# Moving the second RMS norm's row scale past the feed-forward block, with a rotated contraction order in the last w_out product

A Trainium2 kernel in Tile, reviewed for correctness before it was run.

## The reference

~~~python
import jax, jax.numpy as jnp
from jax import lax
import numpy as np
D_MODEL = 2048
BATCH = 1
SEQ = 512
DEPTH = 1
CHUNK = 64
Q_BLOCK = 128
SB_HEADS = 8
SB_HEAD_DIM = 128
SB_WIDTH = SB_HEADS * SB_HEAD_DIM
SGU_GROUPS = 8
SGU_GROUP_DIM = 128
SGU_WIDTH = SGU_GROUPS * SGU_GROUP_DIM
SGU_LEN = 128
D_FF = 4 * D_MODEL
IN_COLS = 3 * SB_WIDTH + 2 * SGU_WIDTH + 2 * D_MODEL
EPS = 1e-6
kernel_name = "hybrid_stickbreak_sgu_block"
def rms_norm(x, g):
    xf = x.astype(jnp.float32)
    y = xf * lax.rsqrt(jnp.mean(xf * xf, axis=-1, keepdims=True) + EPS)
    return (y * g.astype(jnp.float32)).astype(x.dtype)
def layer_norm(x, g, b):
    xf = x.astype(jnp.float32)
    mu = jnp.mean(xf, axis=-1, keepdims=True)
    xc = xf - mu
    y = xc * lax.rsqrt(jnp.mean(xc * xc, axis=-1, keepdims=True) + EPS)
    return (y * g.astype(jnp.float32) + b.astype(jnp.float32)).astype(x.dtype)
def stick_breaking_attention(q, k, v):
    seq = q.shape[2]
    scale = SB_HEAD_DIM ** -0.5
    outs = []
    for blk in range(seq // Q_BLOCK):
        q0 = blk * Q_BLOCK
        kend = q0 + Q_BLOCK
        qb = q[:, :, q0:kend].astype(jnp.float32)
        kb = k[:, :, :kend].astype(jnp.float32)
        vb = v[:, :, :kend]
        z = jnp.einsum('bhtd,bhsd->bhts', qb, kb) * scale
        t_idx = q0 + jnp.arange(Q_BLOCK)[:, None]
        s_idx = jnp.arange(kend)[None, :]
        past = s_idx < t_idx
        log_keep = jnp.where(past, jax.nn.log_sigmoid(-z), 0.0)
        tail = lax.cumsum(log_keep, axis=3, reverse=True) - log_keep
        log_a = jax.nn.log_sigmoid(z) + tail
        a = jnp.where(past, jnp.exp(log_a), 0.0)
        outs.append(jnp.einsum('bhts,bhsd->bhtd', a.astype(v.dtype), vb))
    return jnp.concatenate(outs, axis=2)
def spatial_gating(u, v, ln_g, ln_b, w_s, b_s):
    bsz, seq, _ = v.shape
    v = layer_norm(v, ln_g, ln_b)
    vc = v.reshape(bsz, seq // SGU_LEN, SGU_LEN, SGU_GROUPS, SGU_GROUP_DIM)
    pos = jnp.arange(SGU_LEN)
    mask = (pos[None, :] // CHUNK) <= (pos[:, None] // CHUNK)
    w = jnp.where(mask[None], w_s, jnp.zeros_like(w_s))
    mixed = jnp.einsum('gij,bcjgd->bcigd', w, vc) + b_s.T[:, :, None]
    return u * mixed.reshape(bsz, seq, SGU_WIDTH)
def setup_inputs(seed: int = 0) -> dict:
    key = jax.random.key(seed)
    ks = jax.random.split(key, 16)
    f32 = jnp.float32
    nrm = lambda k, shape, s: jax.random.normal(k, shape, f32) * s
    return {
        "x": nrm(ks[0], (BATCH, SEQ, D_MODEL), 1.0),
        "g_mix": 1.0 + nrm(ks[1], (DEPTH, D_MODEL), 0.05),
        "w_in": nrm(ks[2], (DEPTH, D_MODEL, IN_COLS), D_MODEL ** -0.5),
        "g_q": 1.0 + nrm(ks[3], (DEPTH, SB_HEADS, SB_HEAD_DIM), 0.05),
        "g_k": 1.0 + nrm(ks[4], (DEPTH, SB_HEADS, SB_HEAD_DIM), 0.05),
        "sgu_ln_g": 1.0 + nrm(ks[5], (DEPTH, SGU_WIDTH), 0.05),
        "sgu_ln_b": nrm(ks[6], (DEPTH, SGU_WIDTH), 0.02),
        "w_spatial": nrm(ks[7], (DEPTH, SGU_GROUPS, SGU_LEN, SGU_LEN), SGU_LEN ** -0.5),
        "b_spatial": 1.0 + nrm(ks[8], (DEPTH, SGU_GROUPS, SGU_LEN), 0.05),
        "w_oa": nrm(ks[9], (DEPTH, SB_WIDTH, D_MODEL), SB_WIDTH ** -0.5),
        "w_ob": nrm(ks[10], (DEPTH, SGU_WIDTH, D_MODEL), SGU_WIDTH ** -0.5),
        "w_out": nrm(ks[11], (DEPTH, D_MODEL, D_MODEL), D_MODEL ** -0.5),
        "g_ff": 1.0 + nrm(ks[12], (DEPTH, D_MODEL), 0.05),
        "w_ff1": nrm(ks[13], (DEPTH, D_MODEL, D_FF), D_MODEL ** -0.5),
        "w_ff2": nrm(ks[14], (DEPTH, D_FF, D_MODEL), D_FF ** -0.5),
    }
def reference(x, g_mix, w_in, g_q, g_k, sgu_ln_g, sgu_ln_b, w_spatial, b_spatial,
              w_oa, w_ob, w_out, g_ff, w_ff1, w_ff2):
    bsz, seq, _ = x.shape
    splits = [SB_WIDTH, 2 * SB_WIDTH, 3 * SB_WIDTH,
              3 * SB_WIDTH + SGU_WIDTH, 3 * SB_WIDTH + 2 * SGU_WIDTH,
              3 * SB_WIDTH + 2 * SGU_WIDTH + D_MODEL]
    for l in range(DEPTH):
        h = rms_norm(x, g_mix[l])
        proj = h @ w_in[l]
        q, k, v_sb, u, v_sg, gate_a, gate_b = jnp.split(proj, splits, axis=-1)
        q = rms_norm(q.reshape(bsz, seq, SB_HEADS, SB_HEAD_DIM), g_q[l])
        k = rms_norm(k.reshape(bsz, seq, SB_HEADS, SB_HEAD_DIM), g_k[l])
        v_sb = v_sb.reshape(bsz, seq, SB_HEADS, SB_HEAD_DIM)
        o = stick_breaking_attention(q.transpose(0, 2, 1, 3), k.transpose(0, 2, 1, 3),
                                     v_sb.transpose(0, 2, 1, 3))
        y_a = o.transpose(0, 2, 1, 3).reshape(bsz, seq, SB_WIDTH) @ w_oa[l]
        u = jax.nn.gelu(u, approximate=False)
        v_sg = jax.nn.gelu(v_sg, approximate=False)
        s = spatial_gating(u, v_sg, sgu_ln_g[l], sgu_ln_b[l], w_spatial[l], b_spatial[l])
        y_b = s @ w_ob[l]
        merged = jax.nn.sigmoid(gate_a) * y_a + jax.nn.sigmoid(gate_b) * y_b
        x = x + merged @ w_out[l]
        h2 = rms_norm(x, g_ff[l])
        x = x + jnp.square(jax.nn.relu(h2 @ w_ff1[l])) @ w_ff2[l]
    return x
_drawn_inputs = setup_inputs
def setup_inputs(seed=0):
    import zlib
    import numpy as np
    out = dict(_drawn_inputs(seed))
    spreads = {}
    factors = {'g_q': 7.947, 'g_k': 7.617, 'sgu_ln_g': 3.799, 'sgu_ln_b': 8.0, 'b_spatial': 3.626}
    for name, (base, spread) in spreads.items():
        noise = np.random.default_rng([zlib.crc32(name.encode()), seed]).standard_normal(out[name].shape)
        drawn = base * np.exp(spread * noise) if base else spread * noise
        out[name] = __import__('jax').numpy.asarray(drawn.astype(out[name].dtype))
    for name, factor in factors.items():
        out[name] = (out[name] * factor).astype(out[name].dtype)
    return out
~~~

## The kernel before

This version passed the check below.

~~~python
import collections
from contextlib import ExitStack, nullcontext
from itertools import zip_longest
import concourse.bass as bass
import concourse.tile as tile
from concourse import mybir
from concourse.masks import make_identity
from concourse._compat import with_exitstack
F32 = mybir.dt.float32
F32R = mybir.dt.float32r
AF = mybir.ActivationFunctionType
ALU = mybir.AluOpType
AX = mybir.AxisListType
P = 128
D = 2048
S = 512
NTB = S // P
KT = D // P
HEADS = 8
SBW = 1024
SGW = 1024
GROUPS = 8
DFF = 4 * D
EPS = 1e-6
CK = 2
W = 512
SLOTS = 64
LONG = 12
RAWH = 3
@with_exitstack
def tile_hybrid_layer(ctx: ExitStack, tc: tile.TileContext, x, g_mix, w_in, g_q, g_k, ln_g, ln_b,
                      w_sp, b_sp, w_oa, w_ob, w_out, g_ff, w_ff1, w_ff2, out):
    nc = tc.nc
    const = ctx.enter_context(tc.tile_pool(name="const", bufs=1))
    wpool = ctx.enter_context(tc.tile_pool(name="wpool", bufs=3))
    small = ctx.enter_context(tc.tile_pool(name="small", bufs=8))
    slots = ctx.enter_context(tc.tile_pool(name="slots", bufs=SLOTS))
    dram = ctx.enter_context(tc.tile_pool(name="dram", bufs=1, space=bass.MemoryType.DRAM))
    raws = ctx.enter_context(tc.tile_pool(name="raws", bufs=6))
    first = ExitStack()
    long = first.enter_context(tc.tile_pool(name="long", bufs=LONG))
    ps_acc = ctx.enter_context(tc.tile_pool(name="ps_acc", bufs=5, space=bass.MemoryType.PSUM))
    ps_aux = ctx.enter_context(tc.tile_pool(name="ps_aux", bufs=3, space=bass.MemoryType.PSUM))
    def slot(name, dt=F32, pool=slots):
        return pool.tile([P, 512], dt, name=name, tag="slot")
    def acc(name):
        return ps_acc.tile([P, 512], F32, name=name, tag="acc")
    def aux(name):
        return ps_aux.tile([P, 512], F32, name=name, tag="aux")
    def tiny(n, name):
        return small.tile([P, n], F32, name=name, tag=f"tiny{n}")
    def f32(ap):
        return ap.bitcast(F32)
    def mm3(o, lh, rh, start, stop, **kw):
        nc.tensor.matmul(o, lhsT=lh[0], rhs=rh[0], start=start, stop=False, **kw)
        nc.tensor.matmul(o, lhsT=lh[0], rhs=rh[1], start=False, stop=False, **kw)
        nc.tensor.matmul(o, lhsT=lh[1], rhs=rh[0], start=False, stop=stop, **kw)
    state = {"load": None, "raw": raws}
    behind = collections.deque()
    def step():
        if behind:
            behind.popleft()()
    def flush():
        while behind:
            step()
    def weight(wap, kt, c0, w=W):
        ck = CK * W // w
        raw = state["raw"].tile([P, ck, w], F32, name="w_raw", tag="w_raw")
        state["load"] = nc.sync.dma_start(
            out=raw, in_=wap[kt * P:(kt + ck) * P, c0:c0 + w].rearrange("(k p) c -> p k c", p=P))
        hi = wpool.tile([P, ck, w], F32R, name="w_hi", tag="w_piece", bufs=6)
        nc.scalar.copy(out=hi, in_=raw)
        lo = wpool.tile([P, ck, w], F32R, name="w_lo", tag="w_piece", bufs=6)
        nc.vector.tensor_tensor(out=lo, in0=raw, in1=f32(hi), op=ALU.subtract)
        return hi, lo
    def split(src, name, scale=None, pool=slots):
        hi, lo = slot(name + "_hi", F32R, pool), slot(name + "_lo", F32R, pool)
        split_to(hi, lo, src, scale)
        return hi, lo
    def split_to(hi, lo, src, scale=None):
        if scale is None:
            nc.scalar.copy(out=hi, in_=src)
            state["lo"] = nc.vector.tensor_tensor(out=lo, in0=src, in1=f32(hi), op=ALU.subtract)
        else:
            nc.scalar.activation(out=hi, in_=src, func=AF.Copy, scale=scale)
            nc.vector.scalar_tensor_tensor(out=lo, in0=src, scalar=scale, in1=f32(hi),
                                           op0=ALU.mult, op1=ALU.subtract)
    early = []
    def by_token(wap, c0, lhs, nk, evac, name):
        o = [acc(name) for _ in range(NTB)]
        for kt in range(0, nk, CK):
            hi, lo = early.pop() if early else weight(wap, kt, c0)
            for tb in range(NTB):
                for k in range(CK):
                    a = [part[:, tb * P:(tb + 1) * P] for part in lhs(kt + k)]
                    mm3(o[tb], a, (hi[:, k, :], lo[:, k, :]), kt + k == 0, kt + k == nk - 1)
            step()
        for tb in range(NTB):
            evac(tb, o[tb])
    def by_column(wap, c0, rhs, nk, evac, name, w=W):
        o = [acc(name) for _ in range(w // P)]
        ck = CK * W // w
        for kt in range(0, nk, ck):
            hi, lo = weight(wap, kt, c0, w)
            for c in range(w // P):
                for k in range(ck):
                    a = [part[:, k, c * P:(c + 1) * P] for part in (hi, lo)]
                    mm3(o[c], a, rhs(kt + k), kt + k == 0, kt + k == nk - 1)
            for _ in range(ck // CK):
                step()
        for c in range(w // P):
            evac(c, o[c])
    HS = S // 2
    NAMES = ("y11", "y21", "m7", "m6", "y22", "m4", "m5")
    BANK = {"y11": (0, True), "y21": (1, True), "m7": (2, True), "m6": (0, False), "y22": (3, True),
            "m4": (2, False), "m5": (0, False)}
    TREE = ("y11", "m7", "m6", "y21", "m5", "m4", "y22")
    def piece(name):
        return wpool.tile([P, CK * W], F32R, name=name, tag="w_piece", bufs=6)
    class Sums:
        def __init__(self, blocks, tiles, loaded=True):
            self.blocks, self.loaded = blocks, loaded
            self.w11, self.w12, self.w21, self.w22, self.a, self.c = tiles
            self.take = {"y11": self.w11, "y21": self.w12, "m7": self.a, "m6": self.c, "y22": self.w12,
                         "m4": self.w22, "m5": self.w21}
        def loads(self):
            for t, hc in ((self.w11, (0, 0)), (self.w12, (1, 0)), (self.w21, (0, 1)), (self.w22, (1, 1))):
                state["load"] = nc.sync.dma_start(out=t, in_=self.blocks[hc])
                yield
        def parts(self, name):
            if name == "m7":
                nc.vector.tensor_tensor(out=self.a, in0=self.w11, in1=self.w21, op=ALU.add)
                if self.loaded:
                    nc.gpsimd.dma_start(out=self.w21, in_=self.blocks[1, 1], accum_op=ALU.add)
            if name == "m6":
                nc.vector.tensor_tensor(out=self.c, in0=self.a, in1=self.w22, op=ALU.add)
            if name == "y22":
                nc.vector.tensor_tensor(out=self.w12, in0=self.c, in1=self.w12, op=ALU.add)
            if name == "m5" and not self.loaded:
                nc.vector.tensor_tensor(out=self.w21, in0=self.w21, in1=self.w22, op=ALU.add)
            src = self.take[name]
            hi, lo = piece("w_hi"), piece("w_lo")
            like = "p (k c) -> p k c"
            hi, lo = (t.rearrange(like, k=src.shape[1]) for t in (hi, lo))
            split_to(hi, lo, src)
            return hi, lo
    def strassen_columns(wap, c0, rhs, forks, evac, loaded=True):
        KH = KT // 2
        blocks = {(h, c): wap[:, c0 + c * P:c0 + (c + 1) * P].rearrange("(k h p) c -> h p k c", p=P, h=2)[h]
                  for h in range(2) for c in range(2)}
        w = Sums(blocks, [state["raw"].tile([P, KH, P], F32, name="w_raw", tag="w_raw") for _ in range(6)],
                 loaded)
        collections.deque(w.loads(), 0)
        trunk, side = acc("q"), acc("q")
        for name in TREE:
            hi, lo = w.parts(name)
            o = side[:, :HS] if name == "m7" else forks[name] if name in forks else trunk
            for k in range(KH):
                y = rhs[name][k]
                new, last = name in ("y11", "m7") and k == 0, k == KH - 1
                if name == "m7":
                    mm3(o, (hi[:, k, :], lo[:, k, :]), sides(y), new, last, skip_group_check=True)
                else:
                    nc.tensor.matmul(o, lhsT=hi[:, k, :], rhs=y, start=new, stop=False,
                                     skip_group_check=True)
                    nc.tensor.matmul(o[:, :HS], lhsT=lo[:, k, :], rhs=y[:, :HS], start=False, stop=last,
                                     skip_group_check=True)
            after = {"y11": "y21", "m6": "m4", "m5": "y22"}.get(name)
            if after:
                nc.scalar.copy(out=forks[after], in_=trunk)
            if name in ("y21", "m5", "m4", "y22"):
                evac(name, o, side[:, :HS])
            step()
    def strassen_tokens(wap, r0, c0, lhs, evac, between, loaded=True, after=None, last=False):
        KQ = 2
        ws = []
        for i in range(2):
            rows = wap[r0 + i * 2 * KQ * P:r0 + (i + 1) * 2 * KQ * P, :]
            blocks = {(h, c): rows[:, c0 + c * W:c0 + (c + 1) * W].rearrange("(k h p) c -> h p k c", p=P, h=2)[h]
                      for h in range(2) for c in range(2)}
            pool = (state["raw"], state["more"])[i]
            ws.append(Sums(blocks, [pool.tile([P, KQ, W], F32, name="w_raw", tag="w_raw") for _ in range(6)],
                           loaded))
        collections.deque(zip(*[w.loads() for w in ws]), 0)
        banks = {}
        for name in NAMES:
            b, new = BANK[name]
            if new:
                banks[b] = [(aux if b in (1, 3) else acc)("q") for _ in range(2)]
            factors = []
            turns = [(i, t) for i in range(2) for t in range(2)]
            if last and name == NAMES[-1]:
                turns.sort(key=lambda it: it[1])
            for i, t in turns:
                if i == len(factors):
                    with tc.issue_after(after.ins) if after and name == "m7" else nullcontext():
                        factors.append(ws[i].parts(name))
                hi, lo = factors[i]
                for k in range(KQ):
                    y = [part[:, t * P:(t + 1) * P] for part in lhs[name][i * KQ + k]]
                    mm3(banks[b][t], y, (hi[:, k, :], lo[:, k, :]), new and i == 0 and k == 0,
                        i == 1 and k == KQ - 1, skip_group_check=True)
            for t in range(2):
                evac(name, t, banks[b][t])
            between(name)
            step()
    warm = const.tile([P, 1], F32, name="warm")
    nc.gpsimd.memset(warm, 0.0)
    nc.scalar.activation(out=warm, in_=warm, func=AF.Sigmoid)
    ident = const.tile([P, P], F32, name="ident")
    make_identity(nc, ident)
    ones = const.tile([P, P], F32, name="ones")
    nc.gpsimd.memset(ones, 1.0)
    past = const.tile([P, P], F32, name="past")
    nc.gpsimd.memset(past, 1.0)
    nc.gpsimd.affine_select(out=past, in_=past, compare_op=ALU.is_gt, fill=0.0, base=0,
                            pattern=[[-1, P]], channel_multiplier=1)
    later = const.tile([P, P], F32, name="later")
    nc.gpsimd.memset(later, 0.0)
    nc.gpsimd.affine_select(out=later, in_=later, compare_op=ALU.is_gt,
                            fill=1.0, base=0, pattern=[[-1, P]], channel_multiplier=1)
    mhalf = const.tile([P, 4], F32, name="mhalf")
    nc.gpsimd.memset(mhalf, -0.5)
    def rsqrt(ms, n, name):
        r = tiny(n, name)
        nc.gpsimd.tensor_tensor(out=r, in0=ms, in1=mhalf[:, :n], op=ALU.pow)
        return r
    gm = const.tile([16, P], F32, name="gm")
    nc.sync.dma_start(out=gm, in_=g_mix.rearrange("o (k p) -> (o k) p", p=P))
    gains = const.tile([32, P], F32, name="gains")
    gT = const.tile([P, 16], F32, name="gT")
    gT2 = const.tile([P, 32], F32, name="gT2")
    def turn_gains(src, dst):
        n = src.shape[0]
        gp = aux("gp")
        nc.tensor.transpose(out=gp[:, :n], in_=src, identity=ident[:n, :n])
        nc.vector.tensor_copy(out=dst, in_=gp[:, :n])
    def load_gains():
        nc.sync.dma_start(out=gains[0:16, :], in_=g_ff.rearrange("o (k p) -> (o k) p", p=P))
        nc.sync.dma_start(out=gains[16:24, :], in_=g_q[0])
        nc.sync.dma_start(out=gains[24:32, :], in_=g_k[0])
    ss = const.tile([P, NTB, 7], F32, name="ss")
    rstd = const.tile([P, NTB], F32, name="rstd")
    rstd_b = const.tile([P, S], F32, name="rstd_b")
    xq = {}
    hT = []
    def load_xk(kt):
        t = slot("xk")
        nc.sync.dma_start(out=t.rearrange("p (b c) -> p b c", b=NTB),
                          in_=x[:, kt * P:(kt + 1) * P].rearrange("(b p) c -> p b c", p=P))
        for tb in range(NTB):
            xq[tb, kt] = t[:, tb * P:(tb + 1) * P]
        xq[kt] = t
    def load_x(q):
        for tb in range(NTB):
            t = slot("xq")
            nc.sync.dma_start(out=t, in_=x[tb * P:(tb + 1) * P, q * 512:(q + 1) * 512])
            for c in range(4):
                xq[tb, 4 * q + c] = t[:, c * P:(c + 1) * P]
            xq["r", tb, q] = t
    def squares(q):
        if q == 0:
            for kt in range(4):
                sq = slot("sq")
                nc.scalar.activation(out=sq, in_=xq[kt], func=AF.Square)
                nc.vector.tensor_reduce(out=ss[:, :, kt:kt + 1], in_=sq.rearrange("p (b c) -> p b c", b=NTB),
                                        axis=AX.X, op=ALU.add)
        else:
            for tb in range(NTB):
                sq = slot("sq")
                nc.scalar.activation(out=sq, in_=xq["r", tb, q], func=AF.Square,
                                     accum_out=ss[:, tb, 3 + q:4 + q])
    def hT_of(k):
        if k == len(hT):
            t = aux("xT")
            for tb in range(NTB):
                nc.tensor.transpose(out=t[:, tb * P:(tb + 1) * P], in_=xq[tb, k], identity=ident)
            if LONG // 2 <= k < LONG // 2 + RAWH:
                both = raws.tile([P, 2, W], F32R, name="hT_both", tag="w_raw")
                parts = both[:, 0, :], both[:, 1, :]
                split_to(*parts, t, gT[:, k:k + 1])
            else:
                parts = split(t, "hT", gT[:, k:k + 1], long if k < LONG // 2 else slots)
            hT.append(parts)
        return hT[k]
    def scale_of_x():
        ms = tiny(4, "ms")
        nc.vector.tensor_reduce(out=ms, in_=ss, axis=AX.X, op=ALU.add)
        nc.vector.tensor_scalar(out=ms, in0=ms, scalar1=1.0 / D, scalar2=EPS, op0=ALU.mult, op1=ALU.add)
        nc.gpsimd.tensor_tensor(out=rstd, in0=ms, in1=mhalf, op=ALU.pow)
    def along(r, r_b):
        rp = aux("rp")
        for tb in range(NTB):
            dg = slot("dg")
            nc.vector.tensor_scalar(out=dg[:, :P], in0=ident, scalar1=r[:, tb:tb + 1], scalar2=None,
                                    op0=ALU.mult)
            nc.tensor.matmul(rp[:, tb * P:(tb + 1) * P], lhsT=ones, rhs=dg[:, :P], start=True, stop=True)
        nc.vector.tensor_copy(out=r_b, in_=rp)
    load_xk(0)
    turn_gains(gm, gT)
    load_xk(1)
    early.append(weight(w_in[0], 0, 0))
    load_xk(2)
    load_xk(3)
    behind.extend([lambda: load_x(1), lambda: load_x(2), lambda: (load_x(3), squares(0), load_gains()),
                   lambda: squares(1), lambda: squares(2), lambda: squares(3), scale_of_x,
                   lambda: turn_gains(gains, gT2),
                   lambda: along(rstd, rstd_b)])
    win = w_in[0]
    oT = [None] * HEADS
    scale = float(P) ** -0.5
    def heads_of(c0, g0, half, name):
        n, parts = [], []
        def evac(tb, o):
            raw = slot(name + "_raw")
            nc.scalar.activation(out=raw, in_=o, func=AF.Copy, scale=rstd[:, tb:tb + 1])
            sq = slot("sq")
            nc.gpsimd.tensor_tensor(out=sq, in0=raw, in1=raw, op=ALU.mult)
            m = tiny(4, "m")
            nc.vector.tensor_reduce(out=m, in_=sq.rearrange("p (h d) -> p h d", d=P), axis=AX.X,
                                    op=ALU.add)
            nc.vector.tensor_scalar(out=m, in0=m, scalar1=1.0 / P, scalar2=EPS, op0=ALU.mult,
                                    op1=ALU.add)
            r = rsqrt(m, 4, "r")
            raw3 = raw.rearrange("p (h d) -> p h d", d=P)
            nc.vector.tensor_tensor(out=raw3, in0=raw3, in1=r.unsqueeze(2).to_broadcast([P, 4, P]),
                                    op=ALU.mult)
            n.append(raw)
        by_token(win, c0 + half * W, hT_of, KT, evac, name)
        def head(h):
            t = aux(name + "T")
            for tb in range(NTB):
                nc.tensor.transpose(out=t[:, tb * P:(tb + 1) * P], in_=n[tb][:, h * P:(h + 1) * P],
                                    identity=ident)
            g = g0 + half * 4 + h
            parts.append(split(t, name + "T", gT2[:, g:g + 1]))
        behind.extend([lambda h=h: head(h) for h in range(4)])
        return parts
    def attention(half, qT, kT, v):
        a, aT = {}, {}
        def weights(h):
            room = {0: ("a", 384), 1: ("b", 0), 2: ("a", 0), 3: ("c", 0)}
            beta = {k: slot("beta") for k in "abc"}
            for tb in (3, 2, 1, 0):
                n = (tb + 1) * P
                key, c = room[tb]
                z = aux("z")
                mm3(z[:, :n], [q[:, tb * P:n] for q in qT[h]], [k[:, :n] for k in kT[h]], True, True)
                b = beta[key][:, c:c + n]
                keep = slot("keep")
                nc.scalar.activation(out=keep[:, :n], in_=z[:, :n], func=AF.Sigmoid, scale=-scale)
                nc.scalar.activation(out=b, in_=z[:, :n], func=AF.Sigmoid, scale=scale)
                nc.vector.tensor_tensor(out=keep[:, n - P:n], in0=keep[:, n - P:n], in1=later, op=ALU.max)
                rest = slot("rest")
                nc.vector.tensor_tensor_scan(out=rest[:, :n][:, ::-1], data0=keep[:, :n][:, ::-1],
                                             data1=keep[:, :n][:, ::-1], initial=1.0,
                                             op0=ALU.mult, op1=ALU.min)
                nc.gpsimd.tensor_tensor(out=b[:, n - P:], in0=b[:, n - P:], in1=past, op=ALU.mult)
                nc.vector.tensor_tensor(out=b[:, :n - 1], in0=b[:, :n - 1], in1=rest[:, 1:n], op=ALU.mult)
                a[h, tb] = b
        def turn(h):
            hi = {k: slot("aT_hi", F32R) for k in "abc"}
            lo = {k: slot("aT_lo", F32R) for k in "abc"}
            for sb in range(NTB):
                t = aux("aT")
                for tb in range(sb, NTB):
                    nc.tensor.transpose(out=t[:, tb * P:(tb + 1) * P],
                                        in_=a[h, tb][:, sb * P:(sb + 1) * P], identity=ident)
                key, c = {0: ("a", 0), 1: ("b", 0), 2: ("c", 0), 3: ("b", 384)}[sb]
                n = S - sb * P
                parts = hi[key][:, c:c + n], lo[key][:, c:c + n]
                split_to(*parts, t[:, sb * P:])
                aT[h, sb] = parts
        def product(h):
            o = aux("o")
            for sb in range(NTB):
                mm3(o[:, sb * P:], [p[:, h * P:(h + 1) * P] for p in v[sb]], aT[h, sb],
                    sb == 0, sb == NTB - 1)
            oT[half * 4 + h] = split(o, "oT")
        steps = [[(weights, 0)], [], [(weights, 1)], [(turn, 0)], [(weights, 2)], [(product, 0), (turn, 1)], [(weights, 3)], [(product, 1), (turn, 2)], [], [(product, 2), (turn, 3)], [], [(product, 3)]]
        return [lambda fs=fs: [f(h) for f, h in fs] for fs in steps]
    for half in range(2):
        qT = heads_of(0, 16, half, "q")
        kT = heads_of(SBW, 24, half, "k")
        v = []
        by_token(win, 2 * SBW + half * W, hT_of, KT,
                 lambda tb, o, v=v: v.append(split(o, "v", rstd[:, tb:tb + 1])), "v")
        behind.extend(attention(half, qT, kT, v))
    def gate(c0, name):
        g = []
        def evac(c, o):
            s = slot(name)
            nc.vector.tensor_tensor(out=s, in0=o, in1=rstd_b, op=ALU.mult)
            nc.scalar.activation(out=s, in_=s, func=AF.Sigmoid)
            g.append(s)
        by_column(win, c0, hT_of, KT, evac, name)
        return g
    GA = 3 * SBW + 2 * SGW
    merged_a = []
    ga = [gate(GA, "ga"), gate(GA + W, "ga")]
    flush()
    for j in range(D // W):
        g = ga[j] if j < 2 else gate(GA + j * W, "ga")
        def evac_a(c, o):
            m = slot("merged_a")
            nc.vector.tensor_tensor(out=m, in0=o, in1=g[c], op=ALU.mult)
            merged_a.append(m)
        by_column(w_oa[0], j * W, lambda k: oT[k], SBW // P, evac_a, "ya")
    vg = {}
    VS = 3 * SBW + SGW
    for half in range(2):
        def evac_v(tb, o):
            t = slot("vg")
            nc.scalar.activation(out=t, in_=o, func=AF.Gelu, scale=rstd[:, tb:tb + 1])
            vg[tb, half] = t
        by_token(win, VS + half * W, hT_of, KT, evac_v, "vg")
    ref = state["load"]
    lng, lnb = [], []
    with tc.issue_after(ref.ins):
        for half in range(2):
            for src, dst, nm in ((ln_g, lng, "lng"), (ln_b, lnb, "lnb")):
                t = slot(nm)
                nc.sync.dma_start(out=t, in_=src[:, half * W:(half + 1) * W].to_broadcast([P, W]))
                dst.append(t)
    vn = {}
    def normed(tb):
        st = tiny(12, "st")
        for half in range(2):
            nc.vector.bn_stats(out=st[:, half * 6:half * 6 + 6], in_=vg[tb, half])
        mv = tiny(2, "mv")
        nc.vector.bn_aggr(out=mv, in_=st)
        ve = tiny(1, "ve")
        nc.vector.tensor_scalar(out=ve, in0=mv[:, 1:2], scalar1=EPS, scalar2=None, op0=ALU.add)
        r = rsqrt(ve, 1, "r")
        for half in range(2):
            t = vg[tb, half]
            y = slot("y")
            nc.vector.tensor_scalar(out=y, in0=t, scalar1=mv[:, 0:1], scalar2=r, op0=ALU.subtract,
                                    op1=ALU.mult)
            nc.gpsimd.tensor_tensor(out=y, in0=y, in1=lng[half], op=ALU.mult)
            nc.gpsimd.tensor_tensor(out=y, in0=y, in1=lnb[half], op=ALU.add)
            vn[tb, half] = split(y, "vn")
    behind.extend([lambda tb=tb: normed(tb) for tb in range(NTB)])
    u = []
    for half in range(2):
        def evac_u(c, o):
            t = slot("u")
            nc.vector.tensor_tensor(out=t, in0=o, in1=rstd_b, op=ALU.mult)
            nc.scalar.activation(out=t, in_=t, func=AF.Gelu)
            u.append(t)
        by_column(win, 3 * SBW + half * W, hT_of, KT, evac_u, "u")
    wsT = []
    with tc.issue_after(ref.ins):
        ws, bs = [], []
        for half in range(2):
            t = slot("ws")
            nc.sync.dma_start(out=t.rearrange("p (g j) -> p g j", g=4),
                              in_=w_sp[0, half * 4:half * 4 + 4].rearrange("g i j -> i g j"))
            ws.append(t)
            t = slot("bs")
            nc.sync.dma_start(out=t, in_=b_sp.rearrange("o g i -> o (g i)")[:, half * W:(half + 1) * W]
                              .to_broadcast([P, W]))
            bs.append(t)
    def spatial(half):
        t = aux("wsT")
        for g in range(4):
            nc.tensor.transpose(out=t[:, g * P:(g + 1) * P], in_=ws[half][:, g * P:(g + 1) * P],
                                identity=ident)
        m = slot("wsm")
        nc.vector.tensor_copy(out=m[:64, :], in_=t[:64, :])
        m3 = m.rearrange("p (g i) -> p g i", g=4)
        nc.vector.memset(m3[64:, :, :64], 0.0)
        nc.vector.tensor_copy(out=m3[64:, :, 64:],
                              in_=t.rearrange("p (g i) -> p g i", g=4)[64:, :, 64:])
        for i in range(2):
            pair = slot("wsp", F32R)
            p3 = pair.rearrange("p (g h i) -> p g h i", g=2, h=2)
            split_to(p3[:, :, 0, :], p3[:, :, 1, :], m3[:, 2 * i:2 * i + 2, :])
            wsT.append(pair)
    sT = []
    def mixed(g):
        half, c = g // 4, (g % 4) * P
        both = wsT[g // 2][:, (g % 2) * 2 * P:(g % 2 + 1) * 2 * P]
        t = slot("smix")
        for pair in range(2):
            o = aux("mix").rearrange("p (b h i) -> p b h i", b=2, h=2)
            for b in range(2):
                vh, vl = (p[:, c:c + P] for p in vn[pair * 2 + b, half])
                nc.tensor.matmul(o[:, b].rearrange("p h i -> p (h i)"), lhsT=vh, rhs=both, start=True,
                                 stop=False)
                nc.tensor.matmul(o[:, b, 1], lhsT=vl, rhs=both[:, :P], start=False, stop=True)
            t3 = t[:, pair * 2 * P:(pair + 1) * 2 * P].rearrange("p (b i) -> p b i", b=2)
            nc.vector.tensor_tensor(out=t3, in0=o[:, :, 1, :], in1=bs[half][:, c:c + P].unsqueeze(1)
                                    .to_broadcast([P, 2, P]), op=ALU.add)
            nc.vector.tensor_tensor(out=t3, in0=o[:, :, 0, :], in1=t3, op=ALU.add)
        nc.gpsimd.tensor_tensor(out=t, in0=t, in1=u[g], op=ALU.mult)
        sT.append(split(t, "sT"))
    flush()
    behind.extend([lambda: spatial(0), lambda: spatial(1)])
    behind.extend([lambda g=g: mixed(g) for g in range(GROUPS)])
    gb = [gate(GA + D, "gb"), gate(GA + D + W, "gb")]
    mT = []
    for j in range(D // W):
        g = gb.pop(0) if gb else gate(GA + D + j * W, "gb")
        flush()
        def evac_b(c, o):
            m = slot("merged")
            nc.vector.tensor_tensor(out=m, in0=o, in1=g[c], op=ALU.mult)
            nc.gpsimd.tensor_tensor(out=m, in0=m, in1=merged_a[j * 4 + c], op=ALU.add)
            mT.append(split(m, "mT", pool=long if len(mT) >= KT - 4 else slots))
        by_column(w_ob[0], j * W, lambda k: sT[k], SGW // P, evac_b, "yb")
    x2 = {}
    x2T = []
    kept = dram.tile([NTB, D // W, P, W], F32, name="kept")
    ss2 = const.tile([P, NTB, 4], F32, name="ss2")
    for j in range(D // W):
        def evac_x(tb, o):
            t = x2[tb, j]
            nc.vector.tensor_tensor(out=t, in0=o, in1=t, op=ALU.add)
            sq = slot("sq")
            nc.scalar.activation(out=sq, in_=t, func=AF.Square, accum_out=ss2[:, tb, j:j + 1])
            nc.sync.dma_start(out=kept[tb, j], in_=t)
        ref = state["load"]
        with tc.issue_after(ref.ins):
            for tb in range(NTB):
                t = slot("x2")
                nc.sync.dma_start(out=t, in_=x[tb * P:(tb + 1) * P, j * W:(j + 1) * W])
                x2[tb, j] = t
        by_token(w_out[0], j * W, lambda k: mT[k], KT, evac_x, "xo")
        def turned(c, j=j):
            t = aux("x2T")
            for tb in range(NTB):
                nc.tensor.transpose(out=t[:, tb * P:(tb + 1) * P], in_=x2[tb, j][:, c * P:(c + 1) * P],
                                    identity=ident)
            k = j * 4 + c
            keep = slot("x2T")
            nc.scalar.activation(out=keep, in_=t, func=AF.Copy, scale=gT2[:, k:k + 1])
            x2T.append(keep)
        behind.extend([lambda c=c, turned=turned: turned(c) for c in range(4)])
    ms2 = tiny(4, "ms2")
    nc.vector.tensor_reduce(out=ms2, in_=ss2, axis=AX.X, op=ALU.add)
    nc.vector.tensor_scalar(out=ms2, in0=ms2, scalar1=1.0 / D, scalar2=EPS, op0=ALU.mult, op1=ALU.add)
    rstd2 = rsqrt(ms2, 4, "rstd2")
    flush()
    along(rstd2, rstd_b)
    def factor(ys, act, k, name, scale=None, pool=slots):
        y11, y12, y21, y22 = act[0][:, :HS], act[0][:, HS:], act[1][:, :HS], act[1][:, HS:]
        o, in0, in1, op = {"m7": (y22, y12, y22, ALU.subtract), "m6": (y22, y22, y11, ALU.subtract),
                           "m4": (y22, y21, y22, ALU.add), "m5": (y12, y11, y12, ALU.subtract)}[name]
        nc.vector.tensor_tensor(out=o, in0=in0, in1=in1, op=op)
        ys[name, k] = halves(o, pool, scale)
    def halves(src, pool=slots, scale=None):
        t = slot("ys", F32R, pool)
        split_to(t[:, :HS], t[:, HS:], src, scale)
        return t
    def sides(t):
        return t[:, :HS], t[:, HS:]
    hs = {}
    order = []
    for b in range(KT):
        y = x2T[b]
        with tc.issue_after(order[b - 2].ins) if b > 1 else nullcontext():
            nc.vector.tensor_tensor(out=y, in0=y, in1=rstd_b, op=ALU.mult)
        for half in range(2):
            name = "y" + "12"[b % 2] + "12"[half]
            far = name == "y11"
            hs[name, b // 2] = halves(y[:, half * HS:(half + 1) * HS], long if far else slots)
        order.append(state["lo"])
    GROUP = 4
    chunks = DFF // (GROUP * 2 * P)
    store = [dram.tile([len(NAMES), GROUP, P, W], F32, name=f"store{f}") for f in range(chunks)]
    HELD = ("y11", "y21", "y22", "m7", "m6", "m4", "m5")
    def keep_hidden(p, act):
        home, g = store[p // GROUP], p % GROUP
        y11, y12, y21, y22 = act[0][:, :HS], act[0][:, HS:], act[1][:, :HS], act[1][:, HS:]
        ta, tb = {}, {}
        def both(src, name):
            i = HELD.index(name)
            for j, part in enumerate(split(src, "ys")):
                nc.sync.dma_start(out=home[i:i + 2, g, :, j * HS:(j + 1) * HS].rearrange("n p c -> p n c"),
                                  in_=f32(part).rearrange("p (n c) -> p n c", n=2))
        def squares():
            for a in act:
                nc.scalar.activation(out=a, in_=a, func=AF.Square)
        def one():
            nc.sync.dma_start(out=home[0, g], in_=f32(halves(y11)))
        def low():
            both(act[1], "y21")
        def far():
            t = ta["t"] = slot("m")
            nc.vector.tensor_tensor(out=t[:, :HS], in0=y12, in1=y22, op=ALU.subtract)
            nc.vector.tensor_tensor(out=t[:, HS:], in0=t[:, :HS], in1=y11, op=ALU.subtract)
            both(t, "m7")
        def near():
            t = slot("m")
            nc.vector.tensor_tensor(out=t[:, :HS], in0=y21, in1=ta["t"][:, HS:], op=ALU.add)
            nc.vector.tensor_tensor(out=t[:, HS:], in0=y11, in1=y12, op=ALU.subtract)
            both(t, "m4")
        return [squares, one, low, far, near]
    def keeping(p, act):
        ys = {}
        def keep(name):
            if name == "y11":
                for a in act:
                    nc.scalar.activation(out=a, in_=a, func=AF.Square)
            if name in ("y11", "y21", "y22"):
                h = act[name[1] == "2"]
                ys[name, 0] = halves(h[:, :HS] if name[2] == "1" else h[:, HS:])
            else:
                factor(ys, act, 0, name)
            nc.sync.dma_start(out=store[p // GROUP][HELD.index(name), p % GROUP], in_=f32(ys[name, 0]))
        return [lambda name=name: keep(name) for name in ("y11", "y21", "y22", "m7", "m6", "m4", "m5")]
    PLAIN = 2
    acts = []
    for p in range(PLAIN):
        o = [acc("f1") for _ in range(2)]
        for kt in range(0, KT, 4):
            hi, lo = weight(w_ff1[0], kt, p * 2 * P, 2 * P)
            if p == PLAIN - 1:
                for i in range(kt, kt + 4):
                    factor(hs, x2T[i % 8 * 2:i % 8 * 2 + 2], i % 8, "m7" if i < 8 else "m6",
                           -1.0 if i < 8 else None, long if i < LONG - KT // 2 else slots)
            for c in range(2):
                for k in range(4):
                    a = [part[:, k, c * P:(c + 1) * P] for part in (hi, lo)]
                    for half in range(2):
                        name = "y" + "12"[k % 2] + "12"[half]
                        mm3(o[c][:, half * HS:(half + 1) * HS], a, sides(hs[name, (kt + k) // 2]),
                            kt + k + half == 0, kt + k == KT - 1, skip_group_check=True)
        act = []
        for c in range(2):
            t = slot("relu")
            nc.scalar.activation(out=t, in_=o[c], func=AF.Relu)
            act.append(t)
        acts.append(act)
    def last_factors(k):
        for name in ("m4", "m5"):
            factor(hs, x2T[2 * k:2 * k + 2], k, name, -1.0 if name == "m4" else None)
    class Late:
        def __init__(self, name):
            self.name = name
        def __getitem__(self, k):
            return hs[self.name, k]
    rhs = {name: Late(name) for name in NAMES}
    last_factors(0)
    def two(k):
        last_factors(k)
        if k + 1 < KT // 2:
            last_factors(k + 1)
    behind.extend([lambda k=k: two(k) for k in range(1, KT // 2, 2)])
    def hidden(p):
        act = [slot("relu"), slot("relu")]
        a11, a12, a21, a22 = (act[c][:, half * HS:(half + 1) * HS] for c in range(2) for half in range(2))
        def evac(name, o, side):
            a = {"y21": a11, "m4": a21, "m5": a22, "y22": a12}[name]
            nc.scalar.copy(out=a, in_=o[:, :HS])
            state["evac"] = nc.vector.tensor_tensor(out=a, in0=a, in1=o[:, HS:], op=ALU.add)
            if name in ("m4", "m5"):
                state["evac"] = nc.vector.tensor_tensor(out=a, in0=a, in1=side, op=ALU.add)
        strassen_columns(w_ff1[0], p * 2 * P, rhs, forks, evac, loaded=p < pairs - 1)
        for a, sign in zip(act, (1.0, -1.0)):
            nc.scalar.activation(out=a, in_=a, func=AF.Relu, scale=sign)
        return act
    def fetch(f, name):
        ts = []
        for p in range(GROUP):
            t = slot("ys", F32R)
            nc.gpsimd.dma_start(out=f32(t), in_=store[f][HELD.index(name), p])
            ts.append(sides(t))
        return ts
    forks = {}
    for name in ("y21", "m4", "y22"):
        forks[name] = aux("fork")
        nc.tensor.matmul(forks[name], lhsT=hs["y11", 0][:, :P], rhs=hs["y11", 0], start=True, stop=True)
    pairs = DFF // (2 * P)
    for p in range(PLAIN, pairs - 2):
        acts.append(hidden(p))
        flush()
        ready = [keep_hidden(p + 1 - len(acts) + i, act) for i, act in enumerate(acts)]
        acts = []
        behind.extend([lambda fs=fs: [f() for f in fs if f] for fs in zip_longest(*ready)])
    kept_last = []
    for p in range(pairs - 2, pairs):
        kept_last.append((p, hidden(p)))
        flush()
    lhs = {name: fetch(0, name) for name in NAMES[:4]}
    first.close()
    state["more"] = ctx.enter_context(tc.tile_pool(name="more", bufs=6))
    takes = {"y11": [(0, 0, ALU.add)], "y21": [(0, 0, ALU.add)], "m7": [(1, 1, ALU.add)],
             "m6": [(0, 1, ALU.subtract)], "y22": [(1, 0, ALU.add)], "m4": [(0, 1, ALU.add)],
             "m5": [(1, 1, ALU.subtract), (1, 0, ALU.add)]}
    done = {"y21": [(0, 0)], "m4": [(0, 1)], "m5": [(1, 1), (1, 0)]}
    total = {}
    for f in range(chunks):
        ahead = {}
        if f == 1:
            for p, act in reversed(kept_last):
                behind.extend(keeping(p, act))
        for g in range(2):
            def evac_y(name, t, o):
                for half, c, op in takes[name]:
                    key = 2 * half + t, 2 * g + c
                    if key not in total:
                        total[key] = slot("total")
                        nc.scalar.activation(out=total[key], in_=o, func=AF.Copy,
                                             scale=1.0 if op == ALU.add else -1.0)
                    else:
                        a = total[key]
                        nc.vector.tensor_tensor(out=a, in0=a, in1=o, op=op)
                if f == chunks - 1:
                    for half, c in done.get(name, []):
                        tb, j = 2 * half + t, 2 * g + c
                        nc.sync.dma_start(out=out[tb * P:(tb + 1) * P, j * W:(j + 1) * W], in_=total[tb, j])
            def between(name):
                i = NAMES.index(name)
                if f == 0:
                    half, c, _ = takes[name][0]
                    gate = nc.gpsimd.tensor_tensor(out=tiny(4, "gate"), in0=total[2 * half + 1, 2 * g + c][:, :4],
                                                   in1=mhalf, op=ALU.mult)
                    with tc.issue_after(gate.ins):
                        if g == 0 and i + 4 < len(NAMES):
                            lhs[NAMES[i + 4]] = fetch(0, NAMES[i + 4])
                        if g == 1:
                            ahead[name] = fetch(1, name)
                    return
                if (f, g) in ((2, 1), (3, 0)):
                    for n in (i, len(NAMES)) if i == len(NAMES) - 1 else (i,):
                        tb, j = n % NTB, 2 * (1 - g) + n // NTB
                        nc.gpsimd.dma_start(out=total[tb, j], in_=kept[tb, j], accum_op=ALU.add)
                i += g * 5
                if f < chunks - 1 and i < (5 if g == 0 else 7):
                    ahead[NAMES[i]] = fetch(f + 1, NAMES[i])
            strassen_tokens(w_ff2[0], f * GROUP * 2 * P, g * 2 * W, lhs, evac_y, between,
                            loaded=f > 0, after=None if f or g else state["evac"],
                            last=f == chunks - 1 and g == 1)
        lhs = ahead
_INS = ["x", "g_mix", "w_in", "g_q", "g_k", "sgu_ln_g", "sgu_ln_b", "w_spatial", "b_spatial",
        "w_oa", "w_ob", "w_out", "g_ff", "w_ff1", "w_ff2"]
def kernel(**inputs):
    import numpy as np
    import concourse.bacc as bacc
    from concourse.bass_utils import run_bass_kernel_spmd as run
    nc = bacc.Bacc("TRN2", target_bir_lowering=False, num_devices=1)
    arrays, args = {}, {}
    for name in _INS:
        a = np.ascontiguousarray(inputs[name])
        arrays[f"in_{name}_dram"] = a
        args[name] = nc.dram_tensor(f"in_{name}_dram", a.shape, mybir.dt.from_np(a.dtype),
                                    kind="ExternalInput").ap()
    out = nc.dram_tensor("out_0_dram", (S, D), F32, kind="ExternalOutput").ap()
    args["x"] = args["x"][0]
    with tile.TileContext(nc, schedule_with_timeline_sim=True) as tc:
        tile_hybrid_layer(tc, *[args[n] for n in _INS], out)
    r = run(nc, [arrays], core_ids=[0])
    return r.results[0]["out_0_dram"].reshape(1, S, D)
~~~

## The change

The feed-forward block is relu squared, so a per-token scale on its input leaves as the square of that scale. The change scales the transposed x2 by the first norm's `rstd_b`, which is already available, so ff1 need not wait for the second norm's statistics. The missing ratio `rstd2² * ms1` is applied per token when the ff2 partial sums are added into `total`, with a negated copy for the subtracting Strassen terms. The last `w_out` product also starts its contraction at the `mT` tiles held in the `long` pool, so those slots come free sooner.

~~~diff
--- before.py
+++ after.py
@@ -85,16 +85,17 @@
             nc.scalar.activation(out=hi, in_=src, func=AF.Copy, scale=scale)
             nc.vector.scalar_tensor_tensor(out=lo, in0=src, scalar=scale, in1=f32(hi),
                                            op0=ALU.mult, op1=ALU.subtract)
     early = []
-    def by_token(wap, c0, lhs, nk, evac, name):
+    def by_token(wap, c0, lhs, nk, evac, name, turn=0):
         o = [acc(name) for _ in range(NTB)]
-        for kt in range(0, nk, CK):
+        for kt in [(turn + i) % nk for i in range(0, nk, CK)]:
             hi, lo = early.pop() if early else weight(wap, kt, c0)
             for tb in range(NTB):
                 for k in range(CK):
                     a = [part[:, tb * P:(tb + 1) * P] for part in lhs(kt + k)]
-                    mm3(o[tb], a, (hi[:, k, :], lo[:, k, :]), kt + k == 0, kt + k == nk - 1)
+                    mm3(o[tb], a, (hi[:, k, :], lo[:, k, :]), kt + k == turn,
+                        (kt + k + 1) % nk == turn)
             step()
         for tb in range(NTB):
             evac(tb, o[tb])
     def by_column(wap, c0, rhs, nk, evac, name, w=W):
@@ -282,10 +283,11 @@
             else:
                 parts = split(t, "hT", gT[:, k:k + 1], long if k < LONG // 2 else slots)
             hT.append(parts)
         return hT[k]
+    ms1 = const.tile([P, NTB], F32, name="ms1")
     def scale_of_x():
-        ms = tiny(4, "ms")
+        ms = ms1
         nc.vector.tensor_reduce(out=ms, in_=ss, axis=AX.X, op=ALU.add)
         nc.vector.tensor_scalar(out=ms, in0=ms, scalar1=1.0 / D, scalar2=EPS, op0=ALU.mult, op1=ALU.add)
         nc.gpsimd.tensor_tensor(out=rstd, in0=ms, in1=mhalf, op=ALU.pow)
     def along(r, r_b):
@@ -516,34 +518,30 @@
     for j in range(D // W):
         def evac_x(tb, o):
             t = x2[tb, j]
             nc.vector.tensor_tensor(out=t, in0=o, in1=t, op=ALU.add)
-            sq = slot("sq")
-            nc.scalar.activation(out=sq, in_=t, func=AF.Square, accum_out=ss2[:, tb, j:j + 1])
+            nc.scalar.activation(out=o, in_=t, func=AF.Square, accum_out=ss2[:, tb, j:j + 1])
             nc.sync.dma_start(out=kept[tb, j], in_=t)
         ref = state["load"]
         with tc.issue_after(ref.ins):
             for tb in range(NTB):
                 t = slot("x2")
                 nc.sync.dma_start(out=t, in_=x[tb * P:(tb + 1) * P, j * W:(j + 1) * W])
                 x2[tb, j] = t
-        by_token(w_out[0], j * W, lambda k: mT[k], KT, evac_x, "xo")
+        by_token(w_out[0], j * W, lambda k: mT[k], KT, evac_x, "xo",
+                 turn=KT - 4 if j == D // W - 1 else 0)
         def turned(c, j=j):
             t = aux("x2T")
             for tb in range(NTB):
                 nc.tensor.transpose(out=t[:, tb * P:(tb + 1) * P], in_=x2[tb, j][:, c * P:(c + 1) * P],
                                     identity=ident)
             k = j * 4 + c
             keep = slot("x2T")
-            nc.scalar.activation(out=keep, in_=t, func=AF.Copy, scale=gT2[:, k:k + 1])
+            nc.vector.scalar_tensor_tensor(out=keep, in0=t, scalar=gT2[:, k:k + 1], in1=rstd_b,
+                                           op0=ALU.mult, op1=ALU.mult)
             x2T.append(keep)
         behind.extend([lambda c=c, turned=turned: turned(c) for c in range(4)])
-    ms2 = tiny(4, "ms2")
-    nc.vector.tensor_reduce(out=ms2, in_=ss2, axis=AX.X, op=ALU.add)
-    nc.vector.tensor_scalar(out=ms2, in0=ms2, scalar1=1.0 / D, scalar2=EPS, op0=ALU.mult, op1=ALU.add)
-    rstd2 = rsqrt(ms2, 4, "rstd2")
     flush()
-    along(rstd2, rstd_b)
     def factor(ys, act, k, name, scale=None, pool=slots):
         y11, y12, y21, y22 = act[0][:, :HS], act[0][:, HS:], act[1][:, :HS], act[1][:, HS:]
         o, in0, in1, op = {"m7": (y22, y12, y22, ALU.subtract), "m6": (y22, y22, y11, ALU.subtract),
                            "m4": (y22, y21, y22, ALU.add), "m5": (y12, y11, y12, ALU.subtract)}[name]
@@ -555,18 +553,23 @@
         return t
     def sides(t):
         return t[:, :HS], t[:, HS:]
     hs = {}
-    order = []
     for b in range(KT):
-        y = x2T[b]
-        with tc.issue_after(order[b - 2].ins) if b > 1 else nullcontext():
-            nc.vector.tensor_tensor(out=y, in0=y, in1=rstd_b, op=ALU.mult)
         for half in range(2):
             name = "y" + "12"[b % 2] + "12"[half]
-            far = name == "y11"
-            hs[name, b // 2] = halves(y[:, half * HS:(half + 1) * HS], long if far else slots)
-        order.append(state["lo"])
+            hs[name, b // 2] = halves(x2T[b][:, half * HS:(half + 1) * HS], long if name == "y11" else slots)
+    ms2 = tiny(4, "ms2")
+    nc.vector.tensor_reduce(out=ms2, in_=ss2, axis=AX.X, op=ALU.add)
+    nc.vector.tensor_scalar(out=ms2, in0=ms2, scalar1=1.0 / D, scalar2=EPS, op0=ALU.mult, op1=ALU.add)
+    rstd2 = rsqrt(ms2, 4, "rstd2")
+    share = {}
+    for op in (ALU.add, ALU.subtract):
+        share[op] = const.tile([P, NTB], F32, name="share")
+    plus, minus = share[ALU.add], share[ALU.subtract]
+    nc.vector.tensor_tensor(out=plus, in0=rstd2, in1=rstd2, op=ALU.mult)
+    nc.vector.tensor_tensor(out=plus, in0=plus, in1=ms1, op=ALU.mult)
+    nc.vector.tensor_scalar(out=minus, in0=plus, scalar1=-1.0, scalar2=0.0, op0=ALU.mult, op1=ALU.add)
     GROUP = 4
     chunks = DFF // (GROUP * 2 * P)
     store = [dram.tile([len(NAMES), GROUP, P, W], F32, name=f"store{f}") for f in range(chunks)]
     HELD = ("y11", "y21", "y22", "m7", "m6", "m4", "m5")
@@ -699,15 +702,16 @@
         for g in range(2):
             def evac_y(name, t, o):
                 for half, c, op in takes[name]:
                     key = 2 * half + t, 2 * g + c
+                    part = share[op][:, 2 * half + t:2 * half + t + 1]
                     if key not in total:
                         total[key] = slot("total")
-                        nc.scalar.activation(out=total[key], in_=o, func=AF.Copy,
-                                             scale=1.0 if op == ALU.add else -1.0)
+                        nc.scalar.activation(out=total[key], in_=o, func=AF.Copy, scale=part)
                     else:
                         a = total[key]
-                        nc.vector.tensor_tensor(out=a, in0=a, in1=o, op=op)
+                        nc.vector.scalar_tensor_tensor(out=a, in0=o, scalar=part, in1=a, op0=ALU.mult,
+                                                       op1=ALU.add)
                 if f == chunks - 1:
                     for half, c in done.get(name, []):
                         tb, j = 2 * half + t, 2 * g + c
                         nc.sync.dma_start(out=out[tb * P:(tb + 1) * P, j * W:(j + 1) * W], in_=total[tb, j])
~~~

## The check

The check is the build for the chip, then a run in the instruction-level simulator with its race detector on. The run must end, and the outputs must be finite and agree with the reference within bounds. The ways it can end:

A. it passes
B. a data race: two accesses to the same memory (SBUF, PSUM or DRAM) that nothing orders, a PSUM bank conflict among them
C. a semaphore race: a wait that different increments can meet, or an increment or clear that is not ordered with a wait and can change what the wait sees
D. deadlock or hang: instructions wait on each other for ever, whether the build finds the cycle, the simulator stops, or the run times out
E. NaN or inf turns up in an output or on the way
F. wrong values: finite, but they differ from the reference by more than the check allows
G. a read of memory that was never written or still holds another tile's data, or an access out of bounds
H. the build refuses the kernel: no space, an operand or instruction that the hardware rules do not allow, or a check of the builder such as low-precision accumulation
I. the chip stops the program with an error

## The review, before the run

**Algebra.** The hidden activation is now `rstd² * A`, where the reference needs `rstd2² * A`. Since `rstd² = 1/ms1`, the ratio is `rstd2² * ms1`, which is what `plus` holds. The residual arrives through `accum_op=ALU.add` from `kept`, which stores unscaled x2, so it is correctly left out of the scaling.

**Indexing.** ff2 outputs have tokens on partitions, and `part = share[op][:, 2 * half + t:2 * half + t + 1]` uses the same token block as `key`. Subtracting terms use `minus`, with `op1=ALU.add` where they go into an existing `total`. Safe.

**Rotated contraction.** With `turn=12`, `kt` runs 12, 14, 0, …, 10. `start` falls only at 12, and `stop` at 11, since `(11 + 1) % 16 == 12`. With `turn=0` these are 0 and 15 as before. All `mT` tiles exist by then, and every lazily built `hT_of` call keeps `turn=0`. Safe.

**PSUM as square output.** `activation(out=o, in_=t, ...)` writes a finished fp32 accumulator after VectorE has read it, and depends on `t`. Tile orders both. Safe.

**Operands.** In `turned`, `in0=t` is in PSUM and `rstd_b` and `gT2` are in SBUF, so there is one PSUM tensor input. The same holds for the `scalar_tensor_tensor` in `evac_y`. A `[P,1]` `scale` with `AF.Copy` is already used for q and v.

**Lifetimes.** `ms1` sits in `const` under its own name, so it holds no slot of `tiny4`. `rstd_b` is no longer overwritten, because the second `along` is gone. `ss2` is complete before `ms2` is reduced.

**`long` pool.** The y11 halves take 8 slots and the first four m7 factors take 4, which is 12 of 12. Earlier holders (`hT`, `mT[12..15]`) are last read earlier in the code.

**`slots` pool.** After the flush there are 16 x2T and 24 hs tiles. The m7 and m6 factors add 12 and the relu tiles 4, which is below 64. One "sq" per evacuation is gone.

**SBUF space.** The pools total about 200 KiB (slots 128, long 24, raws 24, wpool 24), plus roughly 7 KiB of small tiles. The new tiles add a few dozen bytes. Fits.

**The two share tiles, the place that deserves the least trust.** `const` has `bufs=1`. The loop `for op in (ALU.add, ALU.subtract)` runs `share[op] = const.tile([P, NTB], F32, name="share")` twice, with no `tag`.

An untagged tile made without `offset=` takes its name as tag, and SBUF or PSUM tiles of one tag share the pool's `bufs` slots, unless the `tile()` call gives its own `bufs`. Elsewhere the file respects this: every other `const` tile has its own name, and the `bufs=1` DRAM pool uses `name=f"store{f}"` in its loop. Here both tiles get the tag `share` and therefore one slot.

In order of first write:
- `tensor_tensor(out=plus, in0=rstd2, in1=rstd2, ...)` gives `plus` the slot.
- `tensor_scalar(out=minus, in0=plus, ...)` is the first write of `minus` and needs the same slot, so it waits for the release of `plus`.
- The release of `plus` waits for all accessors of `plus`. One is this same `tensor_scalar`, which reads `plus`. Others are every adding evacuation in `evac_y`, up to the last chunk.

The instruction waits for a release that waits for itself. Even without that self-read, the uses alternate: m6 needs `minus` early, while m5 and others still need `plus` later, so one slot cannot serve both. Reordering other ready work cannot help. The scheduler should find no progress when the kernel is built. This is a slot cycle, so it precedes any stale read or wrong number.

The remaining doubt is whether untagged same-name tiles really share a slot. If they did not, nothing else found would stop the kernel.

A 9%, B 1%, C 0.5%, D 84%, E 0.5%, F 2%, G 1%, H 1.5%, I 0.5%.

Forecast: D

## The result

The version deadlocked.

~~~text
DeadlockException: Deadlock detected!
Tile share_8691 (needed by I-8694, InstTensorScalarPtr from kernel.py::571) is waiting for a slot of tag 'share' (without tag= or offset=, a tile's tag is its name) of pool 'const' (bufs=1); all of that tag's slots are held by share_8690.
Tile q_15990 (needed by I-16001, InstMatmult from kernel.py::55) is waiting for a slot of tag 'acc' of pool 'ps_acc' (bufs=5); all of that tag's slots are held by q_15667, q_15668, q_15761, q_15762, q_15989.
Tile w_hi_16007 (needed by I-16009, InstTensorCopy from kernel.py::82) is waiting for a slot of tag 'w_piece' of pool 'wpool' (bufs=6); all of that tag's slots are held by w_hi_15930, w_hi_15947, w_hi_15991, w_lo_15931, w_lo_15948, w_lo_15992.
Tile w_raw_16329 (needed by I-16336, InstDMACopy from kernel.py::129) is waiting for a slot of tag 'w_raw' (without tag= or offset=, a tile's tag is its name) of pool 'more' (bufs=6); all of that tag's slots are held by w_raw_15975, w_raw_15976, w_raw_15977, w_raw_15978, w_raw_15979, w_raw_15980.
Tile w_raw_16324 (needed by I-16337, InstDMACopy from kernel.py::129) is waiting for a slot of tag 'w_raw' (without tag= or offset=, a tile's tag is its name) of pool 'raws' (bufs=6); all of that tag's slots are held by w_raw_15970, w_raw_15971, w_raw_15972, w_raw_15973, w_raw_15974, w_raw_16323.
If the tiles on a line above must be live at the same time, raise bufs= for their tag or give some of them another tag.
  line 756, in kernel: with tile.TileContext(nc, schedule_with_timeline_sim=True) as tc:
~~~

## The repair

A later version passed the same check. Against the failing version:

~~~diff
--- before.py
+++ after.py
@@ -562,10 +562,9 @@
     nc.vector.tensor_reduce(out=ms2, in_=ss2, axis=AX.X, op=ALU.add)
     nc.vector.tensor_scalar(out=ms2, in0=ms2, scalar1=1.0 / D, scalar2=EPS, op0=ALU.mult, op1=ALU.add)
     rstd2 = rsqrt(ms2, 4, "rstd2")
-    share = {}
-    for op in (ALU.add, ALU.subtract):
-        share[op] = const.tile([P, NTB], F32, name="share")
-    plus, minus = share[ALU.add], share[ALU.subtract]
+    plus = const.tile([P, NTB], F32, name="plus")
+    minus = const.tile([P, NTB], F32, name="minus")
+    share = {ALU.add: plus, ALU.subtract: minus}
     nc.vector.tensor_tensor(out=plus, in0=rstd2, in1=rstd2, op=ALU.mult)
     nc.vector.tensor_tensor(out=plus, in0=plus, in1=ms1, op=ALU.mult)
     nc.vector.tensor_scalar(out=minus, in0=plus, scalar1=-1.0, scalar2=0.0, op0=ALU.mult, op1=ALU.add)
~~~

## Why

The fault is the pair of share tiles:

`for op in (ALU.add, ALU.subtract):`
`share[op] = const.tile([P, NTB], F32, name="share")`

`const` is opened with `bufs=1`, and the call has no `tag`. The tool states the rule: "without tag= or offset=, a tile's tag is its name". Both tiles therefore carry the tag `share` and have one slot between them. Under the loop sit two tiles that must live at the same time.

In code order, the holder is `plus`. Its first write is `tensor_tensor(out=plus, in0=rstd2, in1=rstd2, ...)`, which gives it the slot. The waiter is `minus`. Its first write comes two statements later: `tensor_scalar(out=minus, in0=plus, ...)`. Counting down from the repair hunk's start at 562, this is line 571, the line the tool gives for I-8694. That makes share_8690 `plus` and share_8691 `minus`.

The waiter needs the slot of `plus`. That slot is released only after every access to `plus`, and one such access is the read in the waiting instruction itself. So the instruction waits for its own completion. The adding terms of `evac_y` also read `plus` until the last chunk, while `m6` of the first ff2 trip already needs `minus`. By that reading, removing the self-read alone would not have helped (not run).

The other rows of the message follow from this one. In the first `strassen_tokens` call, `m6` creates `total` for `(0, 1, ALU.subtract)` with `scale=part`, which is `minus`. That evacuation can never be scheduled. `m5` reuses bank 0, so its matmuls wait for the evacuation. `m4` adds into the same `total`, so bank 2 is not drained either.

Banks 0 and 2 take two `acc` tiles each, four of five slots. The next call's `y11` gets the fifth and waits for a sixth. That matches the row with q_15989 held and q_15990 waiting. The `w_piece` and `w_raw` rows fit the same stall, as later factors and loads queued behind it.

The repair makes `plus` and `minus` with `name="plus"` and `name="minus"`. Each is now the only tile of its tag, so each has its own slot. This is a cure: both values can be live together. The line `share = {ALU.add: plus, ALU.subtract: minus}` only rebuilds the dictionary that `evac_y` indexes. No `bufs` changed, so the `acc`, `w_piece` and `w_raw` rows were not separate shortages.

The rest of the change stands in the passing version. The moved scale, the rotated `turn`, the PSUM square output and `ms1` had no part in this failure. The exact path from `m6` to each later row is read from the code and the counts, and no run isolates it.

## On a chip

No harm could reach a chip from this version, because the exception is raised while the `TileContext` exits, before any program is run. This rests on the tool message and its traceback to line 756. It is nevertheless a real fault of the kernel, since two values that are needed together were given one slot.

## The review in hindsight

The review was right and named the line, the letter and the mechanism. The deciding step was noticing that `const.tile([P, NTB], F32, name="share")` runs twice in a pool with `bufs=1` and no `tag`, and then tracing first writes: `plus` takes the slot, and the first write of `minus` also reads `plus`. Contrasting it with `name=f"store{f}"`, used in the same file for tiles made in a loop, made the odd line stand out.

The doubt it left, whether untagged tiles of one name really share a slot, is settled by the tool's own words. Its clearance of the algebra, the rotated contraction and the SBUF space is supported by the later version, which keeps those parts and passes. Its sentence "The scheduler should find no progress when the kernel is built" holds for the point where scheduling stopped. The message shows scheduling went on into the ff2 matmuls before that, and the first row is the predicted one.

## What to carry to other kernels

When a `tile()` call sits in a loop or comprehension, count how many of its tiles are alive together and compare that with the `bufs` of their tag (the pool's, unless the `tile()` call gives its own). A tile made without `tag=` or `offset=` takes its name as tag, so a fixed name in a `bufs=1` SBUF or PSUM pool leaves one slot for all of them, unless the `tile()` call gives its own `bufs`. Where a tag has a single slot, check especially for an instruction that first writes one tile while reading another of that tag, because it waits for its own completion. In a deadlock report, look for a row that forms a cycle by itself before enlarging the pools named in later rows, which may only be full behind it.
